# A change to a kernel

A Trainium2 kernel in Tile. Each change is traced through the code before it is run; then its result is given, and at the end why.

## The inputs

From the reference program:

~~~python
D_MODEL = 1024
BATCH = 1
SEQ = 256
DEPTH = 1
A_HEADS = 8
A_HEAD_DIM = 128
IDX_HEADS = 8
IDX_DIM = 64
TOPK_MAX = 256
Q_BLOCK = 128
REL_BUCKETS = 32
REL_MAX_DIST = 128
B_HEADS = 8
B_HEAD_DIM = D_MODEL // B_HEADS
B_CHUNK = 64
C_HEADS = 4
C_QK_DIM = 256
C_V_DIM = 512
C_CHUNK = 128
N_GROUPS = 4
EXPERTS_PER_GROUP = 8
N_EXPERTS = N_GROUPS * EXPERTS_PER_GROUP
EXPERT_TOPK = 2
D_EXPERT = 512
EPS = 1e-6
A_WIDTH = A_HEADS * A_HEAD_DIM
B_WIDTH = B_HEADS * B_HEAD_DIM
C_QK_WIDTH = C_HEADS * C_QK_DIM
C_V_WIDTH = C_HEADS * C_V_DIM
IN_SPLITS = (A_WIDTH, A_WIDTH, A_WIDTH, IDX_HEADS * IDX_DIM, IDX_DIM, IDX_HEADS,
             B_WIDTH, B_WIDTH, B_WIDTH, B_WIDTH,
             C_QK_WIDTH, C_QK_WIDTH, C_V_WIDTH, C_V_WIDTH,
             D_MODEL, D_MODEL, D_MODEL)
N_IN = sum(IN_SPLITS)
kernel_name = 'hybrid_dsa_hgrn2_retnet_hmoe'
_drawn_inputs = setup_inputs
def setup_inputs(seed: int = 0) -> dict:
    key = jax.random.key(seed)
    ks = jax.random.split(key, 22)
    D = D_MODEL
    def nrm(k, shape, scale):
        return jax.random.normal(k, shape, jnp.float32) * scale
    return {
        'x': nrm(ks[0], (BATCH, SEQ, D), 1.0),
        'c': nrm(ks[1], (BATCH, D), 1.0),
        'rel_bias': nrm(ks[2], (REL_BUCKETS, A_HEADS), 0.5),
        'hgrn_lb_raw': nrm(ks[3], (DEPTH, B_WIDTH), 0.5),
        'norm1_g': 1.0 + nrm(ks[4], (DEPTH, D), 0.05),
        'norm2_g': 1.0 + nrm(ks[5], (DEPTH, D), 0.05),
        'ada_w': nrm(ks[6], (DEPTH, D, 6 * D), 0.5 * D ** -0.5),
        'ada_b': nrm(ks[7], (DEPTH, 6 * D), 0.02),
        'w_in': nrm(ks[8], (DEPTH, D, N_IN), D ** -0.5),
        'hgrn_norm_g': 1.0 + nrm(ks[9], (DEPTH, B_HEAD_DIM), 0.05),
        'w_branch_a': nrm(ks[10], (DEPTH, A_WIDTH, D), A_WIDTH ** -0.5),
        'w_branch_b': nrm(ks[11], (DEPTH, B_WIDTH, D), B_WIDTH ** -0.5),
        'w_branch_c': nrm(ks[12], (DEPTH, C_V_WIDTH, D), C_V_WIDTH ** -0.5),
        'w_out': nrm(ks[13], (DEPTH, D, D), D ** -0.5),
        'router_group_w': nrm(ks[14], (DEPTH, D, N_GROUPS), D ** -0.5),
        'router_group_b': nrm(ks[15], (DEPTH, N_GROUPS), 0.01),
        'router_expert_w': nrm(ks[16], (DEPTH, D, N_EXPERTS), D ** -0.5),
        'router_expert_b': nrm(ks[17], (DEPTH, N_EXPERTS), 0.01),
        'expert_w_gate': nrm(ks[18], (DEPTH, N_EXPERTS, D, D_EXPERT), D ** -0.5),
        'expert_w_up': nrm(ks[19], (DEPTH, N_EXPERTS, D, D_EXPERT), D ** -0.5),
        'expert_w_down': nrm(ks[20], (DEPTH, N_EXPERTS, D_EXPERT, D), D_EXPERT ** -0.5),
        'final_norm_g': 1.0 + nrm(ks[21], (D,), 0.05),
    }
def setup_inputs(seed=0):
    import zlib
    import numpy as np
    out = dict(_drawn_inputs(seed))
    spreads = {}
    factors = {'norm2_g': 3.286, 'hgrn_norm_g': 4.966, 'router_group_b': 64.0, 'router_expert_b': 8.0}
    for name, (base, spread) in spreads.items():
        noise = np.random.default_rng([zlib.crc32(name.encode()), seed]).standard_normal(out[name].shape)
        drawn = base * np.exp(spread * noise) if base else spread * noise
        out[name] = jnp.asarray(drawn.astype(out[name].dtype))
    for name, factor in factors.items():
        out[name] = (out[name] * factor).astype(out[name].dtype)
    return out
~~~

## The kernel

This version passes the check below. Parts that the changes do not touch are left out, as marked.

~~~python
import numpy as np
from contextlib import ExitStack, nullcontext
import concourse.bass as bass
from concourse import mybir
F32 = mybir.dt.float32
F32R = mybir.dt.float32r
BF = mybir.dt.bfloat16
U8 = mybir.dt.uint8
I32 = mybir.dt.int32
AF = mybir.ActivationFunctionType
OP = mybir.AluOpType
AX = mybir.AxisListType
PSUM = bass.MemoryType.PSUM
DRAM = bass.MemoryType.DRAM
S = 256
EPS = 1e-6
NEG = -1e30
GONE = -3e38
SPLITS = (1024, 1024, 1024, 512, 64, 8, 1024, 1024, 1024, 1024,
          1024, 1024, 2048, 2048, 1024, 1024, 1024)
NAMES = ("aq", "ak", "av", "iq", "ik", "iw", "bq", "bf", "bi", "bg",
         "cq", "ck", "cv", "cg", "ga", "gb", "gc")
def stream_plan():
    wide = lambda n, j, q=2: [(n, j, i) for i in range(q)]
    plan = wide("av", 0)
    for n in ("aq", "ak"):
        plan += [(n, 2), (n, 3)]
    plan += wide("av", 1) + wide("ga", 0) + wide("ga", 1)
    for g in range(2):
        for n in ("bq", "bf"):
            plan += [(n, 2 * g), (n, 2 * g + 1)]
        plan += wide("bi", g) + wide("bg", g)
    for n in ("wa", "gb", "wb"):
        plan += wide(n, 0) + wide(n, 1)
    for h in range(4):
        plan += [("cq", h), ("ck", h)] + wide("cv", h) + wide("cg", h)
    plan += wide("gc", 0) + wide("wc", 0, 4) + wide("gc", 1) + wide("wc", 1, 4)
    plan += [("wo", j) for j in range(4)]
    return plan
def with_rest(name, j, *_):
    return name in ("ga", "wb") or name in ("bi", "bg") and j == 0 or name in ("bq", "bf") and j < 2
def bucket_table():
    d = np.arange(S)
    relf = np.maximum(d, 1).astype(np.float32)
    large = 16 + (np.log(relf / np.float32(16)) / np.float32(np.log(128 / 16))
                  * np.float32(16)).astype(np.int32)
    return np.where(d < 16, d, np.minimum(large, 31))
CST = {}
def make_consts():
    groups = {"k": [], "o": [], "i": [], "p": [], "r": []}
    def put(g, name, a):
        a = np.asarray(a, np.float64)
        p = np.zeros((128, a.shape[1]), np.float64)
        p[:a.shape[0]] = a
        o = sum(c.shape[1] for c in groups[g])
        CST[name] = (g, o, o + a.shape[1], a.shape[0])
        groups[g].append(p)
# ... lines 58 to 85 left out
def level_masks():
    i = np.arange(128)
    m = [i[:, None] == i[None]]
    for n in (1, 2, 4, 8, 16, 32, 64):
        same = (i[:, None] // (2 * n)) == (i[None] // (2 * n))
        m.append(same & (i[:, None] // n % 2 == 0) & (i[None] // n % 2 == 1))
    return np.ascontiguousarray(np.stack(m, 1).astype(np.float32).reshape(128, 8 * 128))
CONST = make_consts()
MASKS = level_masks()
def lay(w, kt):
    n = w.shape[1]
    return w.reshape(kt, 128, n).transpose(1, 0, 2).reshape(128, kt * n)
def prep(inp):
# ... lines 99 to 103 left out
    for n in ("cq", "ck"):
        cols[n] = cols[n].reshape(4, 256)[:, eo].reshape(-1)
    src = {"wa": f["w_branch_a"][0], "wb": f["w_branch_b"][0], "wc": f["w_branch_c"][0], "wo": f["w_out"][0]}
    tiles = []
# ... lines 108 to 111 left out
    w0 = w_in[:, np.concatenate([cols["iq"], cols["aq"][:512], cols["ak"][:512],
                                 cols["iw"], cols["ik"][:56], cols["ik"]])].reshape(8, 128, 1664)
    ada = f["ada_w"][0].T.reshape(48, 128, 1024)
    first = np.stack([ada[:8], ada[8:16]], 1)
    ada = np.concatenate([first, ada[16:].reshape(16, 2, 128, 1024)])
    ada = ada.transpose(0, 2, 1, 3).reshape(24, 128, 2048)
    gate, up = [f[n][0].reshape(8, 4, 8, 128, 512).transpose(0, 2, 3, 1, 4).reshape(8, 8, 128, 2048)
                for n in ("expert_w_gate", "expert_w_up")]
    down = f["expert_w_down"][0].reshape(8, 4, 4, 128, 2, 512).transpose(0, 4, 2, 3, 1, 5).reshape(8, 8, 128, 2048)
    col = lambda v, n: v.reshape(n, 128).T
    vec = np.concatenate([
# ... lines 123 to 142 left out
class Kern:
    def __init__(self, tc, d):
        self.tc, self.nc, self.d = tc, tc.nc, d
    def pool(self, stack, name, bufs=1, **kw):
        kw.setdefault("reuse_waits", "tile")
        return stack.enter_context(self.tc.tile_pool(name=name, bufs=bufs, **kw))
    def right(self, stack, name, bufs=1):
        return self.pool(stack, name, bufs, side="right")
    def mm(self, out, a, b, first, last):
        return self.nc.tensor.matmul(out, a, b, start=first, stop=last)
    def split(self, hi, lo, src):
        self.nc.scalar.copy(hi, src)
        self.nc.vector.tensor_sub(lo, src, hi.bitcast(F32))
    def step(self):
        for lane in (self.steps, self.aside):
            while lane:
                try:
                    next(lane[0])
                    break
                except StopIteration:
                    lane.pop(0)
    def finish_steps(self):
        while self.steps:
            self.step()
    def fetch(self, i):
# ... lines 168 to 171 left out
        if w is None:
            w = self.ring.tile([128, 2048], F32, name="w")
# ... lines 174 to 177 left out
        hi = self.hp.tile([128, 2048], F32R, name="hi")
        with tc.high_priority(offset=self.boost):
            self.last_hi = nc.scalar.copy(hi, w).ins
            lo = self.lp.tile([128, 2048], F32R, name="lo")
# ... lines 182 to 184 left out
    def take(self, *key):
# ... lines 186 to 193 left out
        n = 3 if key[0] == "wo" and key[1] else 1
        self.e_slots(self.e_wait[:n])
        self.e_wait = self.e_wait[n:]
        return self.W[i]
    def cm(self, ps, w, x, half=None):
        hi, lo = (a.rearrange("p (k n) -> p k n", k=len(x)) for a in w)
        ks = range(len(x)) if half is None else range(4 * half, 4 * half + 4)
        todo = [(u, k, w, l) for w, parts in ((hi, (0, 1)), (lo, (0,))) for u in range(ps.shape[1])
                for k in ks for l in parts]
        for i, (u, k, w, l) in enumerate(todo):
            m = self.mm(ps[:, u, :], w[:, k, u * 128:u * 128 + 128], x[k][l],
                        half != 1 and i == 0, half != 0 and i == len(todo) - 1)
        return m.ins
    def proj_cm(self, name, j):
        w = self.take(name, j)
        ps = self.pj.tile([128, 2, S], F32, name="pj")
        self.cm(ps, w, self.hx)
        return ps
    def wide(self, name, j, x):
        ps = [self.pj.tile([128, 512], F32, name="pj") for _ in range(2)]
        n = len(x) // 4
        for q in range(n):
            hi, lo = (a.rearrange("p (k n) -> p k n", k=4) for a in self.take(name, j, q))
            for t in range(2):
                c = slice(t * 128, t * 128 + 128)
                todo = [(x[4 * q + k][l], w, k) for w, parts in ((hi, (0, 1)), (lo, (0,)))
                        for k in range(4) for l in parts]
                for i, (a, w, k) in enumerate(todo):
                    self.mm(ps[t], a[:, c], w[:, k, :], q == 0 and i == 0, q == n - 1 and i == len(todo) - 1)
        return ps
    def proj_tm(self, name, j):
        return self.wide(name, j, self.hx)
    def cs(self, name):
        g, a, b, p = CST[name]
        return self.cst[g][:p, a:b]
    def consts(self, g, pool, q=None):
        self.cst[g] = pool.tile(list(CONST[g].shape), F32, name="cst_" + g)
        (q or self.nc.gpsimd).dma_start(self.cst[g], self.d["c" + g])
    def start(self, early, qf):
# ... lines 233 to 236 left out
        cr = early.tile([1, 1024], F32, name="cr")
        nc.scalar.dma_start(cr, d["c"])
        vec = self.vec = cp.tile([128, 81], F32, name="vec")
# ... lines 240 to 243 left out
        ones = self.ones = cp.tile([128, 128], F32, name="ones")
        nc.gpsimd.memset(ones, 1.0)
        half = early.tile([1, 128], F32, name="halves")
        nc.vector.memset(half, 0.5)
        self.nhalf = cp.tile([128, 16], F32, name="nhalf")
        nc.gpsimd.memset(self.nhalf, -0.5)
        self.silu_c = qf.tile([128, 1024], F32, name="silu_c")
        halves = (slice(0, 512), slice(512, 1024))
        cs = []
        for c in halves:
            ps = self.pa.tile([128, 512], F32, name="a")
            self.mm(ps, half, cr[:, c], True, True)
            cs.append((ps, early.tile([128, 512], F32, name="th", bufs=2)))
        xn = early.tile([128, 8, S], F32, name="xn")
        ps = self.pb.tile([128, 2], F32, name="b")
        add = lambda i, j: nc.vector.tensor_add(xn[:, i:i + 2, :], xn[:, i:i + 2, :], xn[:, j:j + 2, :])
# ... lines 260 to 275 left out
        rs = early.tile([128, 2], F32, name="rs")
        self.rsqrt(rs, ps, 1.0 / 1024, early)
        dg = early.tile([128, 2, 128], F32, name="dg")
        dgs = nc.vector.tensor_mul(dg, self.cs("ident")[:, None, :].to_broadcast([128, 2, 128]),
                                   rs[:, :, None].to_broadcast([128, 2, 128])).ins
        pb = self.pb.tile([128, S], F32, name="b")
        self.mm(pb, ones, dg.rearrange("p t s -> p (t s)"), True, True)
        rb = early.tile([128, S], F32, name="rb")
        self.consts("o", early)
        rel = early.tile([32, 8], F32, name="rel")
        nc.gpsimd.dma_start(rel, d["rel"])
        pl = self.pa.tile([8, 512], F32, name="a")
        with tc.issue_after(summed):
            self.mm(pl, rel, self.cs("onehot"), True, True)
        ls = early.tile([8, 512], F32, name="ls")
        nc.scalar.copy(ls, pl)
        self.dr = self.dp.tile([8, 512], F32, name="dr")
        nc.gpsimd.dma_start(self.dr, ls)
        self.mod = cp.tile([128, 48], F32, name="mod")
        self.ada_at = 0
        banks = [self.pj.tile([128, 2, S], F32, name="pj") for _ in range(3)]
        banks += [self.pa.tile([128, 2, S], F32, name="a") for _ in range(3)]
        last = self.pb.tile([128, S], F32, name="b")
        a1 = cp.tile([128, 8], F32, name="a1")
        b1 = cp.tile([128, 8], F32, name="b1")
        nc.vector.tensor_scalar(b1, vec[:, 24:32], 1.0, None, op0=OP.add)
        for k in range(8):
            self.ada_load(k, early)
            w = self.ring.tile([128, 2048], F32, name="w")[:, :1664]
            nc.sync.dma_start(w, d["w0"][k])
            with tc.issue_after(first) if k else nullcontext():
# ... lines 307 to 320 left out
                hi = self.hp.tile([128, 2048], F32R, name="hi")[:, :1664]
                lo = self.lp.tile([128, 2048], F32R, name="lo")[:, :1664]
# ... lines 323 to 342 left out
    def ada_load(self, i, pool=None):
        w = pool.tile([128, 2048], F32, name="aw", bufs=3) if pool else self.ring.tile([128, 2048], F32, name="w")
        self.nc.sync.dma_start(w, self.d["ada"][i])
        self.aw = getattr(self, "aw", {})
        self.aw[i] = w
    def ada_dot(self, i, cols, after=None):
        w = self.aw.pop(i)
        for b, c in enumerate(cols):
            wb = w[:, b * 1024:b * 1024 + 1024]
            with self.tc.issue_after(after) if after and b else nullcontext():
                self.nc.vector.scalar_tensor_tensor(wb, wb, 1.0, self.silu_c, op0=OP.mult, op1=OP.mult,
                                                    accum_out=self.mod[:, c:c + 1])
    def ada_rest(self):
        i = self.ada_at
        if i < 16:
            self.ada_load(8 + i)
            self.ada_dot(8 + i, (16 + 2 * i, 17 + 2 * i))
            self.ada_at += 1
            if self.ada_at == 16:
                self.nc.vector.tensor_add(self.mod[:, 16:], self.mod[:, 16:], self.vec[:, 32:64])
                self.aside.append(self.router_consts())
    def rsqrt(self, out, sums, scale, pool):
        nc = self.nc
        n = sums.shape[1]
        m = pool.tile([128, n], F32, name="rsm")
        nc.vector.tensor_scalar(m, sums, scale, EPS, op0=OP.mult, op1=OP.add)
        return nc.gpsimd.tensor_tensor(out, m, self.nhalf[:, :n], op=OP.pow).ins
    def flipped(self, out, src):
        v = lambda a: a.rearrange("p h (t q) -> p h t q", q=128)
        for i in range(out.shape[1]):
            self.nc.scalar.copy(v(out)[:, i, :, ::-1], v(src)[:, i])
    def index(self, ap, awk, wk, banks, last):
# ... lines 375 to 378 left out
        acc = [acc0, acc1]
        nc.sync.dma_start(cm, d["ci"])
        a = self.dr[:, :]
        self.bm = [ap.tile([128, 8, 128], F32, name="bm0"), ap.tile([128, 8, 256], F32, name="bm1")]
# ... lines 383 to 386 left out
        pk = self.pb.tile([64, S], F32, name="b")
        self.mm(pk, self.cs("ident")[64:, 64:], ik[64:, :], True, True)
        nc.vector.tensor_copy(ik[:64, :], pk)
        iwT = wk.tile([8, 2, 128], F32, name="iwT")
        nc.vector.tensor_copy(iwT[:, :, ::-1], last[:8, :].rearrange("p (t q) -> p t q", t=2))
        pw = self.pb.tile([128, 2, 8], F32, name="b")
        for t in range(2):
            nc.tensor.transpose(pw[:, t, :], iwT[:, t, :], self.cs("ident")[:8, :8])
        iw = wk.tile([128, 2, 8], F32, name="iw")
# ... lines 396 to 399 left out
        for t in range(2):
            n = 128 + 128 * t
            for p in range(4):
                for e in range(2):
                    ps = self.pb.tile([128, n], F32, name="b")
                    r = slice(64 * e, 64 * e + 64)
                    self.mm(ps, iq[r, p, t * 128:t * 128 + 128], ik[r, :n], True, True)
                    rl = wk.tile([128, n], F32, name="rl", bufs=3)
# ... lines 408 to 411 left out
            m8 = awk.tile([128, 8], F32, name="m8", bufs=2)
# ... lines 413 to 419 left out
    def a_proj(self, g, wk, banks=None):
        nc = self.nc
        q = wk.tile([128, 4, S], F32, name="aq")
        k = wk.tile([128, 4, S], F32, name="ak")
        v = wk.tile([128, 2, 512], F32, name="av")
# ... lines 425 to 430 left out
        for t, ps in enumerate(self.proj_tm("av", g)):
            nc.scalar.copy(v[:, t, :], ps)
        return q, k, v
    def o_tiles(self):
        h = self.op.tile([128, 4, S], F32R, name="oH")
        l = self.op.tile([128, 4, S], F32R, name="oL")
        return h, l
    def a_attn(self, g, q, k, v, o, wk):
        nc = self.nc
        ident = self.cs("ident")
        isc = 128.0 ** -0.5
        oH, oL = o
        lg = [wk.tile([128, 4, 128], F32, name="lg0"), wk.tile([128, 4, 256], F32, name="lg1")]
        nm = wk.tile([128, 2, 4], F32, name="nm")
        sm = wk.tile([128, 2, 4], F32, name="sm")
        ps = self.pa.tile([128, 4, 128], F32, name="a")
# ... lines 447 to 449 left out
        for p in range(2):
            ps = self.pa.tile([128, 2, 256], F32, name="a")
# ... lines 452 to 471 left out
        at = {}
        v3 = lambda a: a.rearrange("p (t q) -> p t q", q=128)
        for p in range(3):
            if p:
                po = self.pb.tile([128, 2, S], F32, name="b")
# ... lines 477 to 482 left out
            if p < 2:
                for e in range(2):
                    h = 2 * p + e
                    pt = self.pa.tile([128, 384], F32, name="a")
# ... lines 487 to 489 left out
                    at[h] = wk.tile([128, 384], F32, name="at", bufs=2)
                    nc.scalar.copy(v3(at[h]), v3(pt)[:, :, ::-1])
                yield
    def b_qf(self, g, wk):
        nc = self.nc
        q = wk.tile([128, 4, S], F32, name="bq")
        f = wk.tile([128, 4, S], F32, name="bf")
# ... lines 497 to 507 left out
    def b_rest(self, g, f, wk):
        nc = self.nc
        k = wk.tile([128, 4, S], F32, name="bk", bufs=2)
        v = wk.tile([128, 2, 512], F32, name="bv", bufs=2)
        sg = wk.tile([128, 2, 512], F32, name="bg", bufs=2)
        nc.vector.tensor_scalar(k, f, -1.0, 1.0, op0=OP.mult, op1=OP.add)
        for t, ps in enumerate(self.proj_tm("bi", g)):
            nc.scalar.copy(v[:, t, :], ps)
        for t, ps in enumerate(self.proj_tm("bg", g)):
            self.silu2(sg[:, t, :], ps)
        return k, v, sg
    def silu2(self, out, ps):
        nc = self.nc
        nc.scalar.activation(out, ps, AF.Tanh, scale=0.5)
        nc.vector.scalar_tensor_tensor(out, out, 1.0, ps, op0=OP.add, op1=OP.mult)
    def b_attn(self, q, f, k, v, sg, o, wk):
        nc = self.nc
        ident = self.cs("ident")
        at = wk.tile([128, 3, 4, 128], F32, name="bt")
        diag = at[:, :2].rearrange("p t h s -> p (t h) s")
        nc.gpsimd.memset(diag, 0.0)
        def level(l, qq, kk):
# ... lines 530 to 532 left out
            if n >= 16:
                for b in range(0, 128, 2 * n):
                    ps = self.pa.tile([128, 8, n], F32, name="a")
# ... lines 536 to 540 left out
            elif l:
                ps = self.pa.tile([128, 8, 64 // n, n], F32, name="a")
# ... lines 543 to 548 left out
            else:
                for t in range(2):
                    ps = self.pa.tile([128, 4, 128], F32, name="a")
# ... lines 552 to 556 left out
        qp = wk.tile([128, 4, S], F32, name="qp", tag="qp")
# ... lines 558 to 562 left out
        while n <= 128:
            if n > 1:
# ... lines 565 to 575 left out
                nxt = wk.tile([128, 4, S // n], F32, name="pe%d" % n)
# ... lines 577 to 582 left out
            else:
                ps = self.pa.tile([128, 4, 128], F32, name="a")
# ... lines 585 to 591 left out
        og = wk.tile([128, 2, 512], F32, name="bo", tag="qp")
        og = [og[:, t, :] for t in range(2)]
        ss = wk.tile([128, 8], F32, name="bss")
        rs = wk.tile([128, 8], F32, name="brs")
        pos = []
        for t in range(2):
            po = self.pb.tile([128, 512], F32, name="b")
# ... lines 599 to 616 left out
        for p in range(2):
            pt = self.pa.tile([128, 2, S], F32, name="a")
# ... lines 619 to 623 left out
    def split_s(self, hi, lo, src, scale):
        nc = self.nc
        nc.scalar.activation(hi, src, AF.Identity, scale=scale)
        nc.vector.scalar_tensor_tensor(lo, src, scale, hi.bitcast(F32), op0=OP.mult, op1=OP.subtract)
    def c_head(self, h, o, wk):
# ... lines 629 to 631 left out
        for n in ("cq", "ck"):
            ps = self.proj_cm(n, h)
            t1 = wk.tile([128, 2, S], F32, name="r1", bufs=2)
            t2 = wk.tile([128, 2, S], F32, name="r2", bufs=2)
            r = wk.tile([128, 2, S], F32, name=n, bufs=2)
# ... lines 637 to 641 left out
        v = [wk.tile([128, 2, 512], F32R, name=n, bufs=2) for n in ("cvH", "cvL")]
        sg = wk.tile([128, 2, 512], F32, name="cg", bufs=2)
        self.steps.append(self.c_attn(h, *qk, v, sg, o, wk))
        for t, ps in enumerate(self.proj_tm("cv", h)):
            self.split(v[0][:, t, :], v[1][:, t, :], ps)
        for t, ps in enumerate(self.proj_tm("cg", h)):
            self.silu2(sg[:, t, :], ps)
    def c_attn(self, h, q, k, v, sg, o, wk):
        nc = self.nc
        ident = self.cs("ident")
        yield
        ps = self.pa.tile([128, 384], F32, name="a")
# ... lines 654 to 657 left out
        at = wk.tile([128, 384], F32, name="cat")
        nc.vector.tensor_mul(at, ps, self.cs("dec%d" % h))
        aH, aL = (wk.tile([128, 384], F32R, name=n) for n in ("catH", "catL"))
# ... lines 661 to 663 left out
        ss = wk.tile([128, 2], F32, name="css")
        rs = wk.tile([128, 2], F32, name="crs")
        oH, oL = o
        og = [wk.tile([128, 512], F32, name="co%d" % t) for t in range(2)]
        pos = []
        for t in range(2):
            po = self.pb.tile([128, 512], F32, name="b")
# ... lines 671 to 681 left out
        for p in range(2):
            pt = self.pa.tile([128, 2, S], F32, name="a")
# ... lines 684 to 688 left out
    def gate(self, name, j, tg):
        for t, ps in enumerate(self.proj_tm(name, j)):
            self.nc.scalar.activation(tg[:, t, :], ps, AF.Tanh, scale=0.5)
        return tg
    def merged(self, j):
        return self.mg.rearrange("p k s -> p (k s)").rearrange("p (t n) -> p t n", t=2)[:, :, 512 * j:512 * j + 512]
    def branch(self, name, j, tg, o):
        nc = self.nc
        x = [(h[:, k, :], l[:, k, :]) for h, l in o for k in range(4)]
        m = self.merged(j)
        for t, ps in enumerate(self.wide(name, j, x)):
            g, mt = tg[:, t, :], m[:, t, :]
            if name == "wa":
                nc.vector.scalar_tensor_tensor(mt, g, 1.0, ps, op0=OP.add, op1=OP.mult)
            else:
                nc.vector.scalar_tensor_tensor(g, g, 1.0, ps, op0=OP.add, op1=OP.mult)
                self.merge = (nc.gpsimd if name == "wb" else nc.vector).tensor_add(mt, mt, g).ins
    def turn(self, j, pts, t):
        m = self.merged(j)
        for p in range(2):
            for e in range(2):
                c = slice(256 * p + 128 * e, 256 * p + 128 * e + 128)
                self.nc.tensor.transpose(pts[p][:, e, t * 128:t * 128 + 128], m[:, t, c], self.cs("ident"))
    def turned(self, j, pts):
        for p in range(2):
            k = slice(4 * j + 2 * p, 4 * j + 2 * p + 2)
            self.split(self.hH[:, k, :], self.hL[:, k, :], pts[p])
    def phase1(self):
        nc, tc = self.nc, self.tc
        self.plan = stream_plan()
        self.steps, self.aside, self.e_wait, self.gates = [], [], [], None
        self.W, self.at, self.ahead, self.boost = {}, 0, 2, 400
        self.loaded, self.evac = {}, None
        ctx = self.ctx = ExitStack()
        self.cp = self.pool(ctx, "const")
        self.dp = self.pool(ctx, "dram", space=DRAM)
        ps = ExitStack()
        self.pj = self.pool(ps, "pj", 3, space=PSUM)
        self.pa = self.pool(ps, "pa", 3, space=PSUM)
        self.pb = self.pool(ps, "pb", 2, space=PSUM)
        self.ring = self.pool(ctx, "ring", 4)
        self.hp = self.pool(ctx, "hip", 3)
        self.lp = self.pool(ctx, "lop", 2)
        big = [self.pool(ctx, n) for n in ("xt", "hH", "hL", "mg")]
        self.xt, self.hH, self.hL, self.mg = [
            p.tile([128, 8, S], t, name="x") for p, t in zip(big, (F32, F32R, F32R, F32))]
# ... lines 735 to 742 left out
        self.msk = qf.tile([128, 8, 128], U8, name="msk")
# ... lines 744 to 761 left out
        with b_st as st:
            wk = self.right(st, "bwk")
            mf = self.ring.tile([128, 2048], F32, name="w")[:, :1024]
# ... lines 765 to 773 left out
            tg = [wk.tile([128, 2, 512], F32, name=n, bufs=2) for n in ("bk", "bv")]
# ... lines 775 to 780 left out
        with ExitStack() as st:
# ... lines 782 to 787 left out
            tg = lambda: gwk.tile([128, 2, 512], F32, name="tg")
# ... lines 789 to 794 left out
        pts = [self.pa.tile([128, 2, S], F32, name="a") for _ in range(2)]
# ... lines 796 to 804 left out
        self.pb = self.pool(ctx, "pb2", 2, space=PSUM)
        self.pj = self.pool(ctx, "pj2", 2, space=PSUM)
        self.acc = [[accp.tile([128, 512], F32, name="acc%d%d" % (t, h)) for h in range(2)] for t in range(2)]
        self.x1 = self.right(self.pe, "x1p").tile([128, 2, 1024], F32, name="x1")
        with ExitStack() as st:
            wk = self.pool(st, "owk")
            gh = wk.tile([128, 8], F32, name="gh")
            nc.vector.tensor_scalar(gh, self.mod[:, 16:24], 0.5, None, op0=OP.mult)
            ps = [self.pj.tile([128, 2, S], F32, name="pj") for _ in range(2)]
            pts = [self.pb.tile([128, 2, S], F32, name="b") for _ in range(2)]
# ... lines 815 to 820 left out
            self.pr = self.pb.tile([128, S], F32, name="b")
            for j in range(4):
                if j == 0:
                    ws.append(self.take("wo", 1))
                    self.e_wait += big[3:] + [self.ring] * 4 + [self.hp, self.lp] * 2 + [self.hp]
                    self.cm(ps[1], ws[1], self.hx, 0)
                elif j > 1:
                    ws.append(self.take("wo", j))
                    ps.append(self.pj.tile([128, 2, S], F32, name="pj"))
# ... lines 830 to 836 left out
            self.x1_unit(7, wk)
        self.e_slots(self.e_wait + big[1:3])
        self.last_slot = big[0]
        p1.close()
    def e_pool(self, n):
        self.e_count += n
        self.e_wait += [self.right(self.pe, "e%d" % (self.e_count - i)) for i in range(n)]
    def e_slots(self, pools):
        for p in pools:
            self.E.append(p)
            self.e_load()
    def e_tile(self):
        p = self.E[self.e_at % len(self.E)]
        self.e_at += 1
        return p.tile([128, 2048], F32, name={self.ring: "w", self.hp: "hi", self.lp: "lo"}.get(p, "x"))
    def e_load(self):
        i = self.e_next
        if i < 192:
            self.e_next += 1
            a, r = divmod(i, 24)
            n, k = ("eg", "eu", "ed")[r // 8], r % 8
            t = self.ew[a, n, k] = self.e_tile()
            self.nc.sync.dma_start(t, self.d[n][a, k])
    def lower_bound(self):
        nc = self.nc
        t = lambda n: self.cp.tile([128, 8], F32, name=n)
# ... lines 863 to 872 left out
        self.ngh = self.cp.tile([128, 1], F32, name="ngh")
        nc.vector.tensor_scalar(self.ngh, self.vec[:, 72:73], 0.5, None, op0=OP.mult)
        self.half = self.cp.tile([128, 1], F32, name="half")
        nc.vector.memset(self.half, 0.5)
    def router_consts(self):
# ... lines 878 to 880 left out
        rt = self.rt = self.top.tile([128, 8, 64], F32, name="rt")
# ... lines 882 to 884 left out
        rbb = cp.tile([128, 36], F32, name="rbb")
        nc.sync.dma_start(rbb, bass.AP(tensor=d["rb"].tensor, offset=d["rb"].offset, ap=[[0, 128], [1, 36]]))
        self.a2 = cp.tile([128, 8], F32, name="a2")
        nc.vector.scalar_tensor_tensor(self.a2, self.mod[:, 32:40], 1.0, self.vec[:, 8:16], op0=OP.add, op1=OP.mult)
        self.sh2 = self.mod[:, 24:32]
        sr = self.ring.tile([128, 2048], F32, name="w")[:, :288].rearrange("p (k n) -> p k n", k=8)
        nc.vector.tensor_mul(sr, rt, self.sh2[:, :, None].to_broadcast([128, 8, 36]))
        yield
        ps = self.pa.tile([128, 8, 36], F32, name="a")
        self.mm(ps, self.ones, sr, True, True)
        self.rbias = cp.tile([128, 36], F32, name="rbias")
# ... lines 896 to 899 left out
        self.tri = cp.tile([128, 128], BF, name="tri")
        nc.vector.tensor_copy(self.tri, self.cs("tri"))
        self.one = cp.tile([128, 128], BF, name="one")
        nc.vector.tensor_copy(self.one, self.ones)
    def x1_unit(self, c, wk):
        nc = self.nc
        xq = wk.tile([128, S], F32, name="xq", bufs=2)
        nc.scalar.activation(xq, self.xt[:, c, :], AF.Square)
        self.mm(self.pr[:64, :], self.rt[:, c, :], self.xt[:, c, :], c == 0, c == 7)
        self.mm(self.pr[64:, :], self.ones[:, :64], xq, c == 0, c == 7)
    def turn_x1(self):
        nc = self.nc
        for h in range(2):
            for c in range(4 * h, 4 * h + 4):
                for t in range(2):
                    nc.tensor.transpose(self.acc[t][h][:, c % 4 * 128:c % 4 * 128 + 128],
                                        self.xt[:, c, t * 128:t * 128 + 128], self.cs("ident"))
            for t in range(2):
                nc.scalar.copy(
                    self.x1[:, t, h * 512:h * 512 + 512], self.acc[t][h])
    def router(self, rp, wk):
        nc, tc = self.nc, self.tc
        ident = self.cs("ident")
        room = self.ewk.tile([128, 512], F32, name="th", bufs=2)
        raw = room[:, 256:]
        nc.vector.tensor_copy(raw, self.pr)
        pl = self.pb.tile([128, 2, 128], F32, name="b")
# ... lines 927 to 930 left out
        rs = self.rs = rp.tile([128, 2], F32, name="rs2")
# ... lines 932 to 938 left out
        gmax = wk.tile([128, 2], F32, name="gmax")
        oh = wk.tile([128, 2, 4], F32, name="oh")
        om = wk.tile([128, 2], F32, name="om")
# ... lines 942 to 952 left out
        m8 = wk.tile([128, 2, 8], F32, name="m8")
# ... lines 954 to 959 left out
        asg = wk.tile([128, 2, 32], BF, name="asg")
        nc.vector.tensor_tensor(asg, el, rest, op=OP.is_gt)
        pk = self.pj.tile([128, 3, 32], F32, name="pj")
# ... lines 963 to 967 left out
        rk = self.rk = rp.tile([128, 2, 32], F32, name="rk")
        nc.vector.scalar_tensor_tensor(rk, pk[:, :2, :], 1.0, asg, op0=OP.add, op1=OP.mult)
        yield self.ranked(0)
        with tc.issue_after(self.last_xe):
            ge = wk.tile([128, 2, 4], F32, name="ge")
            nc.vector.tensor_sub(ge, gl, bc(gmax))
            nc.scalar.activation(ge, ge, AF.Exp)
            gp = wk.tile([128, 2], F32, name="gp")
            nc.vector.tensor_reduce(gp, ge, axis=AX.X, op=OP.add)
            nm = wk.tile([128, 2], F32, name="nm")
            nc.vector.tensor_scalar(nm, m8[:, :, 0], -1.0, None, op0=OP.mult)
            w = wk.tile([128, 2], F32, name="w")
# ... lines 980 to 985 left out
            gate = self.gates = rp.tile([128, 2, 32], F32, name="gates")
# ... lines 987 to 990 left out
            cnt = wk.tile([128, 1], F32, name="cnt")
            nc.vector.tensor_reduce(cnt, pk[:, 2, :], axis=AX.X, op=OP.max)
            nc.vector.tensor_scalar(cnt, cnt, 1.0 / 32, 63.0 / 64 - 0.5, op0=OP.mult, op1=OP.add)
            self.rounds = rp.tile([128, 1], I32, name="rounds")
            nc.vector.tensor_copy(self.rounds, cnt)
        yield
    def e_fill(self, n):
        while self.e_next < min(192, n):
            self.e_load()
    def weights(self, a, n, static):
        r = 8 * ("eg", "eu", "ed").index(n)
        if static:
            self.e_fill(24 * a + r + 8)
            w = [self.ew.pop((a, n, k)) for k in range(8)]
        else:
            w = []
            for k in range(8):
                w.append(self.e_tile())
                self.nc.sync.dma_start(w[k], self.d[n][a, k])
        return [t.rearrange("p (e n) -> p e n", e=4) for t in w]
    def slots(self, a, by):
        P = self.rp.tile([128, 2, 128], F32, name="P", bufs=2)
# ... lines 1013 to 1024 left out
    def ranked(self, a):
        return self.slots(a, self.rs)
    def gather(self, P, xe, h, apart=False):
        nc = self.nc
        ps = None
        def unit(u):
            for t in range(2):
                self.mm(ps[:, u, :], self.x1[:, t, (4 * h + u) * 128:(4 * h + u) * 128 + 128], P[:, t, :], t == 0, t == 1)
        for u in range(4):
            if apart or u == 0:
                ps = self.pb.tile([128, 4, 128], F32, name="b")
            for v in (u,) if apart else range(4) if u == 0 else ():
                unit(v)
            k = 4 * h + u
            if u % 2 == 0:
                nc.scalar.activation(xe[k], ps[:, u, :], AF.Identity,
                                     scale=self.a2[:, k:k + 1], bias=self.sh2[:, k:k + 1])
            else:
                self.last_xe = nc.vector.tensor_scalar(xe[k], ps[:, u, :], self.a2[:, k:k + 1], self.sh2[:, k:k + 1],
                                                       op0=OP.mult, op1=OP.add).ins
    def places(self, a):
        nc = self.nc
        P = self.slots(a, self.gates)
        pt = self.pb.tile([128, 2, 128], F32, name="b")
        for t in range(2):
            nc.tensor.transpose(pt[:, t, :], P[:, t, :], self.cs("ident"))
        PT = self.rp.tile([128, 2, 128], F32, name="PT")
        nc.scalar.copy(PT, pt)
        return PT
    def four(self, out, x, w, first, last):
        for e in range(4):
            c = slice(32 * e, 32 * e + 32)
            m = self.mm(out[c, :], x[:, c], w[:, e, :], first, last)
        return m.ins
    def experts(self, a, xe, ahead, pos=None):
        nc, wk = self.nc, self.ewk
        ident = self.cs("ident")
        act = []
        for n in ("eg", "eu"):
            w = self.weights(a, n, pos != "loop")
            ps = self.pj.tile([128, 512], F32, name="pj")
            act.append(ps)
            for k in range(8):
                if k == 4 and n == "eg" and callable(pos):
                    with self.tc.issue_after(m):
                        pos()
                m = self.four(ps, xe[k], w[k], k == 0, k == 7)
            if n == "eg":
                with self.tc.issue_after(self.last_xe):
                    PT = self.places(a)
                if pos == "last":
                    self.prepare(self.rp)
                    self.settle()
            elif pos == "last":
                self.seed(0)
                self.seed(1)
        th = wk.tile([128, 512], F32, name="th", bufs=2)
        nc.scalar.activation(th, act[0], AF.Tanh, scale=0.5)
        nc.vector.scalar_tensor_tensor(th, th, 1.0, act[0], op0=OP.add, op1=OP.mult)
        nc.vector.tensor_mul(th, th, act[1])
        ahead(0)
        pt = self.pb.tile([128, 4, 128], F32, name="b")
        for k in range(4):
            nc.tensor.transpose(pt[:, k, :], th[:, k * 128:k * 128 + 128], ident)
        aT = wk.tile([128, 512], F32, name="th", bufs=2).rearrange("p (k s) -> p k s", k=4)
        nc.scalar.copy(aT, pt)
        ahead(1)
        w = self.weights(a, "ed", pos != "loop")
        os = []
        for h in range(2):
            c = slice(h * 512, h * 512 + 512)
            pd = self.pb.tile([128, 512], F32, name="b")
            for k in range(4):
                self.four(pd, aT[:, k, :], w[4 * h + k], k == 0, k == 3)
            o = wk.tile([128, 512], F32, name="th", bufs=2)
            if pos in ("last", "loop"):
                nc.vector.tensor_mul(o, pd, self.gt2[:, c])
            else:
                nc.vector.tensor_copy(o, pd)
            os.append(o)
        for h in range(2):
            c = slice(h * 512, h * 512 + 512)
            for t in range(2):
                ps = self.pj.tile([128, 512], F32, name="pj") if pos == "loop" else self.acc[t][h]
                self.mm(ps, PT[:, t, :], os[h], pos == "loop" or callable(pos) or (pos, h) == ("last", 0),
                        pos in ("stop", "last", "loop"))
                if pos == "last":
                    if h == 0:
                        nc.vector.tensor_add(self.total[t][h], self.total[t][h], ps)
                    self.square(t, h)
                if pos == "loop":
                    more = wk.tile([128, 512], F32, name="th", bufs=2)
                    nc.scalar.copy(more, ps)
                    nc.vector.tensor_add(self.total[t][h], self.total[t][h], more)
    def more_rounds(self):
        nc, tc = self.nc, self.tc
        xp, *self.E = [p for p in self.E if p not in self.kept]
        self.e_at = 0
        n = nc.values_load(self.rounds[:1, :1], min_val=0, max_val=8)
        with tc.If(n > 1, preferred_fallthrough_block=True):
            with tc.For_i(1, n, 1):
                nc.vector.tensor_scalar(self.cs("iota"), self.cs("iota"), 32.0, None, op0=OP.add)
                for a in range(8):
                    xe = xp.tile([128, 8, 128], F32, name="x")
                    xe = [xe[:, k, :] for k in range(8)]
                    P = self.ranked(a)
                    for h in range(2):
                        self.gather(P, xe, h)
                    self.experts(a, xe, lambda i: None, "loop")
                for h in range(2):
                    for t in range(2):
                        self.square(t, h)
                self.finish()
    def square(self, t, h):
        nc, total = self.nc, self.total[t][h]
        sq = self.ewk.tile([128, 512], F32, name="th", bufs=2)
        nc.scalar.activation(sq, total, AF.Square, accum_out=self.sums[:, h, t:t + 1])
        if h == 0 or t == 0:
            (nc.vector if h else nc.gpsimd).tensor_mul(self.res[:, t, h * 512:h * 512 + 512], total,
                                                       self.fg[:, h * 512:h * 512 + 512])
        if (t, h) == (1, 0):
            nc.vector.tensor_scalar(self.sums[:, 0, :], self.sums[:, 0, :], 1.0 / 1024, EPS, op0=OP.mult, op1=OP.add)
    def prepare(self, rp):
        nc = self.nc
        self.kept = [self.E[(self.e_at + i) % len(self.E)] for i in range(4)]
        self.sums = rp.tile([128, 2, 2], F32, name="sums")
        rows = []
        for v in (self.mod[:, 40:48], self.vec[:, 73:81]):
            w = self.e_tile()
            rows.append(w[:, :1024])
            for h in range(2):
                dg = w[:, 1024 + 512 * h:1536 + 512 * h]
                nc.gpsimd.tensor_mul(dg.rearrange("p (k n) -> p k n", k=4),
                                     self.cs("ident")[:, None, :].to_broadcast([128, 4, 128]),
                                     v[:, 4 * h:4 * h + 4, None].to_broadcast([128, 4, 128]))
                ps = self.pb.tile([128, 512], F32, name="b")
                self.mm(ps, self.ones, dg, True, True)
                nc.scalar.copy(w[:, h * 512:h * 512 + 512], ps)
        self.gt2, self.fg = rows
    def settle(self):
        nc = self.nc
        base = self.e_tile().rearrange("p (t c) -> p t c", t=2)
        self.res = self.e_tile().rearrange("p (t c) -> p t c", t=2)
        self.total = [[base[:, t, :512], self.acc[t][1]] for t in range(2)]
        for h in range(2):
            c = slice(h * 512, h * 512 + 512)
            for t in range(2):
                b = base[:, t, c]
                nc.vector.tensor_mul(b, self.acc[t][h], self.gt2[:, c])
                nc.vector.tensor_add(b, b, self.x1[:, t, c])
        self.base = base
    def seed(self, t):
        self.mm(self.acc[t][1], self.cs("ident"), self.base[:, t, 512:], True, False)
    def finish(self):
        nc, wk, res = self.nc, self.ewk, self.res
        out = self.d["out"]
        rs = wk.tile([128, 2], F32, name="frs")
        nc.vector.scalar_tensor_tensor(rs, self.sums[:, 1, :], 1.0 / 1024, self.sums[:, 0, :],
                                       op0=OP.mult, op1=OP.add)
        nc.gpsimd.tensor_tensor(rs, rs, self.nhalf[:, :2], op=OP.pow)
        for t, h in ((0, 0), (1, 0), (0, 1), (1, 1)):
            y, r = res[:, t, h * 512:h * 512 + 512], rs[:, t:t + 1]
            if (t, h) == (1, 0):
                nc.scalar.mul(y, y, r)
            elif (t, h) == (1, 1):
                nc.vector.scalar_tensor_tensor(y, self.acc[1][1], r, self.fg[:, 512:], op0=OP.mult, op1=OP.mult)
            else:
                nc.vector.tensor_scalar(y, y, r, None, op0=OP.mult)
            (nc.scalar if t else nc.sync).dma_start(out[t * 128:t * 128 + 128, h * 512:h * 512 + 512], y)
    def phase2(self):
        nc = self.nc
        with ExitStack() as st:
            rp = self.rp = self.pool(st, "rp")
            ewk = self.ewk = self.pool(st, "ewk")
            new = lambda: [ewk.tile([128, 128], F32, name="xe", bufs=8) for _ in range(8)]
            xe = new()
            with ExitStack() as s2:
                r = self.router(rp, self.pool(s2, "rwk"))
                P = next(r)
                self.gather(P, xe, 0, True)
                next(r)
                first = lambda: self.gather(P, xe, 1, True)
            for a in range(8):
                n = {}
                def ahead(i):
                    if a < 7:
                        if i == 0:
                            n["P"], n["xe"] = self.ranked(a + 1), new()
                        self.gather(n["P"], n["xe"], i)
                self.experts(a, xe, ahead, {0: first, 6: "stop", 7: "last"}.get(a))
                xe = n.get("xe")
            self.finish()
            self.more_rounds()
        self.pe.close()
def build(tc, **d):
    k = Kern(tc, d)
    k.phase1()
    k.phase2()
    k.ctx.close()
_OUT = ((256, 1024), "float32")
def kernel(**inputs):
# ... lines 1226 to 1231 left out
    for name, a in arrays.items():
        feed["in_" + name] = a
        args[name] = nc.dram_tensor("in_" + name, a.shape, mybir.dt.from_np(a.dtype), kind="ExternalInput").ap()
    args["out"] = nc.dram_tensor("out_0", _OUT[0], mybir.dt.from_np(np.dtype(_OUT[1])), kind="ExternalOutput").ap()
# ... lines 1236 to 1240 left out
~~~

## The check

Each version is built for the chip and then run in the instruction-level simulator with its race detector on. The run must end, and the outputs must be finite and agree with the reference within bounds. A version can fail by a data race, a semaphore race, a deadlock, NaN or inf, wrong values, a read of memory that it has not written, or a refusal by the build. The simulator fills memory that was never written with NaN and refuses most reads of bytes that still belong to an earlier tile. Tile gives a tile its slot at its first write; tiles of one tag take their slots in the order in which the code first writes them, while other ready work may be reordered; a deadlock over slots is found when the kernel is built.

## Change 1, to the kernel above

~~~diff
--- before.py
+++ after.py
@@ -118,6 +118,8 @@
     gate, up = [f[n][0].reshape(8, 4, 8, 128, 512).transpose(0, 2, 3, 1, 4).reshape(8, 8, 128, 2048)
                 for n in ("expert_w_gate", "expert_w_up")]
     down = f["expert_w_down"][0].reshape(8, 4, 4, 128, 2, 512).transpose(0, 4, 2, 3, 1, 5).reshape(8, 8, 128, 2048)
+    last = f["expert_w_down"][0].reshape(8, 4, 2, 2, 128, 4, 256)[7, ..., 2:, :]
+    down[7, 4:] = last.transpose(4, 1, 3, 0, 2, 5).reshape(4, 128, 2048)
     col = lambda v, n: v.reshape(n, 128).T
     vec = np.concatenate([
         col(f["norm1_g"][0], 8), col(f["norm2_g"][0], 8),
@@ -716,7 +718,7 @@
     def phase1(self):
         nc, tc = self.nc, self.tc
         self.plan = stream_plan()
-        self.steps, self.aside, self.e_wait, self.gates = [], [], [], None
+        self.steps, self.aside, self.e_wait, self.gates, self.total = [], [], [], None, None
         self.W, self.at, self.ahead, self.boost = {}, 0, 2, 400
         self.loaded, self.evac = {}, None
         ctx = self.ctx = ExitStack()
@@ -1090,32 +1092,41 @@
         nc.scalar.copy(aT, pt)
         ahead(1)
         w = self.weights(a, "ed", pos != "loop")
+        parts = [(h, 0, 512, [t[:, :, :] for t in w[4 * h:4 * h + 4]]) for h in range(2)]
+        if a == 7:
+            parts[1:] = [(1, 256 * i, 256, [t.rearrange("p e (k n) -> p e k n", k=2)[:, :, k, :]
+                                            for t in w[4 + 2 * i:6 + 2 * i] for k in range(2)]) for i in range(2)]
         os = []
-        for h in range(2):
-            c = slice(h * 512, h * 512 + 512)
-            pd = self.pb.tile([128, 512], F32, name="b")
+        for h, at, n, v in parts:
+            pd = self.pb.tile([128, n], F32, name="b")
             for k in range(4):
-                self.four(pd, aT[:, k, :], w[4 * h + k], k == 0, k == 3)
-            o = wk.tile([128, 512], F32, name="th", bufs=2)
+                self.four(pd, aT[:, k, :], v[k], k == 0, k == 3)
+            o = wk.tile([128, n], F32, name="th", bufs=2)
             if pos in ("last", "loop"):
-                nc.vector.tensor_mul(o, pd, self.gt2[:, c])
+                nc.vector.tensor_mul(o, pd, self.gt2[:, h * 512 + at:h * 512 + at + n])
             else:
                 nc.vector.tensor_copy(o, pd)
             os.append(o)
-        for h in range(2):
-            c = slice(h * 512, h * 512 + 512)
-            for t in range(2):
-                ps = self.pj.tile([128, 512], F32, name="pj") if pos == "loop" else self.acc[t][h]
-                self.mm(ps, PT[:, t, :], os[h], pos == "loop" or callable(pos) or (pos, h) == ("last", 0),
-                        pos in ("stop", "last", "loop"))
-                if pos == "last":
-                    if h == 0:
-                        nc.vector.tensor_add(self.total[t][h], self.total[t][h], ps)
-                    self.square(t, h)
-                if pos == "loop":
-                    more = wk.tile([128, 512], F32, name="th", bufs=2)
-                    nc.scalar.copy(more, ps)
-                    nc.vector.tensor_add(self.total[t][h], self.total[t][h], more)
+            if pos == "last":
+                self.add_part(h, at, n, PT, o, pos)
+        if pos != "last":
+            for (h, at, n, _), o in zip(parts, os):
+                self.add_part(h, at, n, PT, o, pos)
+    def add_part(self, h, at, n, PT, o, pos):
+        nc = self.nc
+        for t in range(2):
+            ps = self.pj.tile([128, n], F32, name="pj") if pos == "loop" else self.acc[t][h][:, at:at + n]
+            total = self.total[t][h][:, at:at + n] if self.total else None
+            self.mm(ps, PT[:, t, :], o, pos == "loop" or callable(pos) or (pos, h) == ("last", 0),
+                    pos in ("stop", "loop") or pos == "last" and (h == 0 or at > 0))
+            if pos == "last":
+                if h == 0:
+                    nc.vector.tensor_add(total, total, ps)
+                self.square(t, h, at, n)
+            if pos == "loop":
+                more = self.ewk.tile([128, n], F32, name="th", bufs=2)
+                nc.scalar.copy(more, ps)
+                nc.vector.tensor_add(total, total, more)
     def more_rounds(self):
         nc, tc = self.nc, self.tc
         xp, *self.E = [p for p in self.E if p not in self.kept]
@@ -1131,23 +1142,27 @@
                     for h in range(2):
                         self.gather(P, xe, h)
                     self.experts(a, xe, lambda i: None, "loop")
-                for h in range(2):
+                for h, at, n in ((0, 0, 512), (1, 0, 256), (1, 256, 256)):
                     for t in range(2):
-                        self.square(t, h)
+                        self.square(t, h, at, n)
                 self.finish()
-    def square(self, t, h):
-        nc, total = self.nc, self.total[t][h]
-        sq = self.ewk.tile([128, 512], F32, name="th", bufs=2)
-        nc.scalar.activation(sq, total, AF.Square, accum_out=self.sums[:, h, t:t + 1])
-        if h == 0 or t == 0:
-            (nc.vector if h else nc.gpsimd).tensor_mul(self.res[:, t, h * 512:h * 512 + 512], total,
-                                                       self.fg[:, h * 512:h * 512 + 512])
-        if (t, h) == (1, 0):
-            nc.vector.tensor_scalar(self.sums[:, 0, :], self.sums[:, 0, :], 1.0 / 1024, EPS, op0=OP.mult, op1=OP.add)
+    def square(self, t, h, at, n):
+        nc, total = self.nc, self.total[t][h][:, at:at + n]
+        p = h + (at > 0)
+        sq = self.ewk.tile([128, n], F32, name="th", bufs=2)
+        nc.scalar.activation(sq, total, AF.Square, accum_out=self.sums[:, p, t:t + 1])
+        if (t, p) != (1, 2):
+            c = slice(h * 512 + at, h * 512 + at + n)
+            (nc.vector if h else nc.gpsimd).tensor_mul(self.res[:, t, c], total, self.fg[:, c])
+        s = self.sums
+        if (t, p) == (1, 0):
+            nc.vector.tensor_scalar(s[:, 0, :], s[:, 0, :], 1.0 / 1024, EPS, op0=OP.mult, op1=OP.add)
+        elif (t, p) == (1, 1):
+            nc.vector.scalar_tensor_tensor(s[:, 0, :], s[:, 1, :], 1.0 / 1024, s[:, 0, :], op0=OP.mult, op1=OP.add)
     def prepare(self, rp):
         nc = self.nc
         self.kept = [self.E[(self.e_at + i) % len(self.E)] for i in range(4)]
-        self.sums = rp.tile([128, 2, 2], F32, name="sums")
+        self.sums = rp.tile([128, 3, 2], F32, name="sums")
         rows = []
         for v in (self.mod[:, 40:48], self.vec[:, 73:81]):
             w = self.e_tile()
@@ -1179,18 +1194,21 @@
         nc, wk, res = self.nc, self.ewk, self.res
         out = self.d["out"]
         rs = wk.tile([128, 2], F32, name="frs")
-        nc.vector.scalar_tensor_tensor(rs, self.sums[:, 1, :], 1.0 / 1024, self.sums[:, 0, :],
+        nc.vector.scalar_tensor_tensor(rs, self.sums[:, 2, :], 1.0 / 1024, self.sums[:, 0, :],
                                        op0=OP.mult, op1=OP.add)
         nc.gpsimd.tensor_tensor(rs, rs, self.nhalf[:, :2], op=OP.pow)
-        for t, h in ((0, 0), (1, 0), (0, 1), (1, 1)):
-            y, r = res[:, t, h * 512:h * 512 + 512], rs[:, t:t + 1]
-            if (t, h) == (1, 0):
-                nc.scalar.mul(y, y, r)
-            elif (t, h) == (1, 1):
-                nc.vector.scalar_tensor_tensor(y, self.acc[1][1], r, self.fg[:, 512:], op0=OP.mult, op1=OP.mult)
-            else:
-                nc.vector.tensor_scalar(y, y, r, None, op0=OP.mult)
-            (nc.scalar if t else nc.sync).dma_start(out[t * 128:t * 128 + 128, h * 512:h * 512 + 512], y)
+        y = lambda t, a, n: (res[:, t, a:a + n], rs[:, t:t + 1])
+        o, r = y(1, 768, 256)
+        nc.vector.scalar_tensor_tensor(o, self.acc[1][1][:, 256:], r, self.fg[:, 768:], op0=OP.mult, op1=OP.mult)
+        o, r = y(0, 0, 512)
+        nc.scalar.mul(o, o, r)
+        for t, a, n in ((1, 512, 256), (0, 512, 512)):
+            o, r = y(t, a, n)
+            nc.vector.tensor_scalar(o, o, r, None, op0=OP.mult)
+        o, r = y(1, 0, 512)
+        nc.gpsimd.tensor_scalar(o, o, r, None, op0=OP.mult)
+        for q, t, a in ((nc.sync, 0, 0), (nc.scalar, 1, 512), (nc.sync, 0, 512), (nc.scalar, 1, 0)):
+            q.dma_start(out[t * 128:t * 128 + 128, a:a + 512], res[:, t, a:a + 512])
     def phase2(self):
         nc = self.nc
         with ExitStack() as st:
~~~

### Trace

1. The diff, in order.
- `prep`: `down[7, 4:]` gets a new column order (DRAM input `ed`).
- `phase1`: `self.total` starts as None.
- `experts`: `parts` replaces `range(2)`. For `a == 7` it has three entries: (0,0,512), (1,0,256), (1,256,256). It touches pool `pb` name "b", `ewk` name "th" (bufs=2) and PSUM `acc`.
- `add_part` (new): the matmul with `PT`, pool `pj` name "pj" in the loop, the "th" tile `more`, and `total`.
- `more_rounds`: six `square` calls of widths 512, 256, 256.
- `square`: part index p = 0, 1, 2; `sums`, `res`.
- `prepare`: `sums` grows from [128,2,2] to [128,3,2], 8 bytes per partition.
- `finish`: new engines, new slices, four stores.

2. Does the new weight order match its reader? The source reshapes to (8 a, 4 e, 2 k1, 2 k2, 128 p, 4 c, 256 n), and `[7, ..., 2:, :]` leaves (e, k1, k2, p, c, n). `transpose(4, 1, 3, 0, 2, 5)` gives (c, k1, p, e, k2, n), so the block is 2c + k1 and the offset in the row is 512e + 256·k2 + n. The reader takes `w[4 + 2 * i:6 + 2 * i]`, thus c = i and k1 = 0, 1, then `"p e (k n) -> p e k n"` with k = k2. The list order is 2·k1 + k2, which is the old k of (4,128). For i=1, third entry: block 7, k2=0, rows 256..383; `aT[:, 2, :]` holds the same rows. `down` comes from a reshape of a transposed array, which numpy copies, so the assignment writes a private array (the building of `f` is left out). The test is `a == 7`, not `pos`, so the loop reads the new order too. This agrees.

3. Are the new PSUM writes legal? `four` writes `out[c, :]` in four separate quadrants of a 256-column tile, with start at k == 0. In the last group, part 0 has start true on `acc[t][0]`, after `settle` has read it. Parts 1 and 2 have start false on `acc[t][1]`, after `seed(t)` started all 512 columns. The Trainium skill's PSUM page says a write without `first_mm` adds where the bit is set; the seed set the bits of both column halves. The sum is base + part in each half. The stop flag differs between the halves; that page says `last_mm` has no observable effect on hardware.

4. Is `total` defined where it is used? For a = 0..6 it is None and the slice is skipped; neither branch uses it. For a = 7, `self.settle()` runs after "eg", before `parts`. In the loop it stays set. Closed.

5. "th" slots for a=7, pos "last". Code order of first writes: th, aT, o0, sq, sq, o1, sq, sq, o2, sq, sq. th holds slot 0, aT slot 1. o0 takes slot 0 after the transposes read th. `add_part` issues the matmuls of o0 straight into `acc`, needing no `pj` slot, so o0 is released and sq follows; each sq has only its writer. The fours of parts 1 and 2 release aT: pd0 and pd1 hold the two `pb` slots, and pd2 takes pd0's slot once `nc.vector.tensor_mul(o, pd, ...)` has read it. Each o is consumed by `add_part` before the next o is needed. No cycle here.

6. "th" slots for a=0..6 in the loop. `os` holds o0 and o1. Then part 0: ps(0,0) and ps(0,1) take the two `pj2` slots (`self.pool(ctx, "pj2", 2, space=PSUM)`), free since act[0] and act[1] were read. Both matmuls of o0 can run, o0 is released, and `more` takes its slot. `tensor_add` then releases `more`, and so on. Two o tiles fit because the two `pj` slots suffice to release one of them.

7. "th" slots for a=7 in the loop: does the third o fit? `if pos == "last": self.add_part(...)` is skipped, so all three o are written before `if pos != "last":` runs any `add_part`. First-write order: th, aT, o0, o1, o2, more(0,0), more(0,1), more(1,0), ...
- o0 takes th's slot. pd2 takes pd0's `pb` slot, its fours finish, aT is released, and o1 takes that slot.
- o2 needs o0 or o1 released. o0's readers are `self.mm(ps, PT[:, t, :], o, ...)` for t=0 and t=1, into ps(0,0) and ps(0,1). Both `pj` slots are free, so these may be scheduled early. o0 goes and o2 takes its slot.
- Now "th" holds o1 and o2, and `pj` holds ps(0,0) and ps(0,1).
- Next in "th" is more(0,0), written by `nc.scalar.copy(more, ps)`. It needs o1 or o2 released.
- o1 is released after its matmuls into ps(1,0) and ps(1,1). ps(1,0) needs a `pj` slot, which ps(0,0) or ps(0,1) gives up only after its own `nc.scalar.copy(more, ps)`.
- o2 likewise waits for ps(2,0) and ps(2,1), later still in the `pj` order.

8. Is there another way out of that ring? Could more(0,0) go before o2? Tiles of one tag are first written in code order, and o2 stands before every `more`. Could ps(1,0) land elsewhere? A 256-wide `pj` tile has the same name, hence the same two slots. Could ps(0,1) leave first? Its only reader is the copy into more(0,1), which follows more(0,0). Could o1 leave after one matmul? Both t = 0 and t = 1 read it. The ring is more(0,0) → o1 → ps(1,0) → ps(0,0) → more(0,0), on any schedule. The run-time count does not matter: `for a in range(8)` stands inside `tc.For_i`, and its body is scheduled when the kernel is built even if `n > 1` is never met.

9. Remaining places. `square`: for (1,0) `sums[:,0]` becomes mean + EPS of part 0; for (1,1) `sums[:,1]`/1024 is added after both t have been written; `finish` adds `sums[:,2]`. All six entries have a writer. `res` is written for every column except t=1, 768..1023, which `finish` writes from `acc[1][1][:, 256:]`. With h=1, `nc.vector.tensor_mul` has one PSUM input, `total`, and `fg` in SBUF; GpSimd takes only h=0, whose total lies in `base`, SBUF. The new `nc.gpsimd.tensor_scalar` reads `res` and `rs`, both SBUF. Each of the four stores covers 512 columns whose writers stand before it; (1,512) has its two halves from two instructions, both earlier.

10. Weighing. Layout, accumulation, sums and stores hold on the printed lines. The fault is in the extra-rounds body at a=7: three "th" tiles kept in a tag of two slots, while two `pj` slots cannot release a second one without `more`. It is certain on every schedule and met at build, before any value is computed. The forecast is a slot deadlock found by the builder.

Verdict before the run: it deadlocks (chance of passing: 4 in 100).

### Result

The version deadlocked.

~~~text
DeadlockException: Deadlock detected!
Tile pj_8834 (needed by I-8835, InstMatmult from kernel.py::154) is waiting for a slot of tag 'pj' (without tag= or offset=, a tile's tag is its name) of pool 'pj2' (bufs=2); all of that tag's slots are held by pj_8824, pj_8829.
Tile th_8826 (needed by I-8827, InstTensorCopy from kernel.py::1128) is waiting for a slot of tag 'th' (without tag= or offset=, a tile's tag is its name) of pool 'ewk' (bufs=2); all of that tag's slots are held by th_8803, th_8822.
If the tiles on a line above must be live at the same time, raise bufs= for their tag or give some of them another tag.
  line 1254, in kernel: with tile.TileContext(nc) as tc:
~~~

## Trying a fix

Step 7 found this ring. Held th_8803 and th_8822 are o1 and o2; held pj_8824 and pj_8829 are ps(0,0) and ps(0,1). The waiting th_8826 is more(0,0), at line 1128, and pj_8834 is ps(1,0), for I-8835. The loop must consume each o before the next.

~~~diff
--- before.py
+++ after.py
@@ -1108,7 +1108,7 @@
                 nc.vector.tensor_copy(o, pd)
             os.append(o)
-            if pos == "last":
+            if pos in ("last", "loop"):
                 self.add_part(h, at, n, PT, o, pos)
-        if pos != "last":
+        if pos not in ("last", "loop"):
             for (h, at, n, _), o in zip(parts, os):
                 self.add_part(h, at, n, PT, o, pos)
~~~

In the loop the "th" order becomes th, aT, o0, more, more, o1, more, more, and for a=7 the same again for o2. Both matmuls of an o fit the two "pj" slots, so it leaves before its second successor. aT leaves once pd2 reuses pd0's slot, which needs only o0 written. No slot is added. The remaining risk is a value or build fault in the new tail that the deadlock hid. Chance of passing: 88 in 100.

The patched version stopped with an error in the simulator.

~~~text
RuntimeError: Attempt to read from psum tensor acc01_4859 but that data is in the middle of an accumulation group. 
~~~

### A second try, on top of the first

The first fault is gone: the build passed, and the simulator now shows one that the deadlock hid. acc01_4859 is acc[0][1]. seed(0) opens a group over its 512 columns, and part (1, 0, 256) adds to columns 0..255 with stop false, since h is 1 and at is 0. square(0, 1, 0, 256) reads those columns before part (1, 256, 256) brings the stop. The change set this off by reading between two parts and deferring the stop; acc[1][1] has the same slip. Each half needs a closed group before its read. In the passing cm a single stop serves columns of both u, so a stop only on part 1 might close the whole bank and leave part 2 adding to a closed group. A seed of its own for each half, the second after the reads of the first, avoids that; gather likewise starts and stops several groups in one bank.

~~~diff
--- before.py
+++ after.py
@@ -1118,6 +1118,8 @@
             ps = self.pj.tile([128, n], F32, name="pj") if pos == "loop" else self.acc[t][h][:, at:at + n]
             total = self.total[t][h][:, at:at + n] if self.total else None
+            if pos == "last" and at:
+                self.seed(t, at)
             self.mm(ps, PT[:, t, :], o, pos == "loop" or callable(pos) or (pos, h) == ("last", 0),
-                    pos in ("stop", "loop") or pos == "last" and (h == 0 or at > 0))
+                    pos in ("stop", "last", "loop"))
             if pos == "last":
                 if h == 0:
@@ -1189,6 +1191,6 @@
                 nc.vector.tensor_add(b, b, self.x1[:, t, c])
         self.base = base
-    def seed(self, t):
-        self.mm(self.acc[t][1], self.cs("ident"), self.base[:, t, 512:], True, False)
+    def seed(self, t, at=0):
+        self.mm(self.acc[t][1][:, at:at + 256], self.cs("ident"), self.base[:, t, 512 + at:768 + at], True, False)
     def finish(self):
         nc, wk, res = self.nc, self.ewk, self.res
~~~

Each 256-column half now runs seed with start, part with stop, then reads. The second seed clears the bank's bits but not its data, and the first half takes no more matmuls. Tile makes that seed wait for square's reads in the bank. The base tile lives on for total anyway, and no new tile is added. Left is a fault in finish or in the sums that neither earlier run reached. Chance of passing: 88 in 100.

The patched version passed the check.

The pass confirms that the loop's slots now suffice at build and that each half of `acc[t][1]` may be read once its group is closed; the patched version was not run on a chip. The patch cures the fault for the check. It gives up the early seed of columns 256..511, which now waits for the reads of the first half, and the loop's deferral of `add_part`. The first try said that the loop must consume each `o` before the next; that is one way out, and the message also names a larger `bufs` or another tag. Neither the need for the second seed nor the loop's values at run time is shown.

## Why change 1 failed

The rule of the first fault comes from the first message and the check's text: a tag has only `bufs` slots, and its tiles are first written in code order. Before the change `os` held two tiles, so freeing the first made room for `more`.

The second rule comes from the second message: the simulator refuses a read of PSUM data in the middle of an accumulation group. Before the change, the one matmul with `PT` into `acc[t][1]` for "last" had stop true and covered all 512 columns that `square` then read. The Trainium skill's PSUM page says that hardware allows a synchronised read of a partial sum inside a group, and that `last_mm` has no observable effect there. This second refusal is therefore a rule of the check; it does not show that a chip would compute wrong values. The second patch, with its extra seed and stop, answers that rule alone, while the first patch removes the deadlock.

On a chip. The build stops while the instructions are being ordered, so no program exists and nothing reaches a chip.

The trace in hindsight. Steps 7 and 8 decided the deadlock, and they hold: three "th" tiles against two slots, and no other way out of the ring. Step 2 rested partly on the left-out building of `f`, and said so.

Step 3 saw that the stop flag differs between the halves, but judged it by the hardware alone. The check also asks that the group be closed before `square` reads it, so step 10's finding that the accumulation holds was too wide for the check.

The pass of the patched version bears out the layout of step 2 and the sums and stores of step 9 for the straight-line part. It does not show that the extra-rounds body, which runs only if `n > 1`, was met with data.

To carry over. When a change splits a loop into more pieces whose results are kept until a later loop consumes them, recount the live tiles against `bufs` in every mode of the body, and follow which slot each consumer needs before it can free one. When pieces of one PSUM tile are read between matmuls, this check also asks that the group of each piece be closed before its read.
